# Vector-engine semaphore count in the group-norm step of the retention output, after the attention norm's scale was deferred

A Trainium2 kernel in raw Bass, reviewed for correctness before it was run.

## The reference

~~~python
import math
import jax, jax.numpy as jnp
from jax import lax
import numpy as np
D_MODEL = 1024
BATCH = 1
SEQ = 512
DEPTH = 1
CONV_WIDTH = D_MODEL // 2
CONV_KERNEL = 31
N_HEADS = 8
HEAD_DIM = 64
ATT_WIDTH = N_HEADS * HEAD_DIM
N_BRANCH = 2
D_FF = -(-8 * D_MODEL // (3 * 256)) * 256
IN_COLS = 2 * CONV_WIDTH + 3 * ATT_WIDTH + N_BRANCH * D_MODEL
Q_BLOCK = 128
EPS = 1e-6
def rmsnorm(x, g):
    xf = x.astype(jnp.float32)
    y = xf * lax.rsqrt(jnp.mean(xf * xf, axis=-1, keepdims=True) + EPS)
    return (y * g.astype(jnp.float32)).astype(x.dtype)
def layernorm(x, g, b):
    xf = x.astype(jnp.float32)
    mu = jnp.mean(xf, axis=-1, keepdims=True)
    xc = xf - mu
    y = xc * lax.rsqrt(jnp.mean(xc * xc, axis=-1, keepdims=True) + EPS)
    return (y * g.astype(jnp.float32) + b.astype(jnp.float32)).astype(x.dtype)
def causal_depthwise_conv(u, w, b):
    ch = u.shape[-1]
    y = lax.conv_general_dilated(
        u, w[:, None, :].astype(u.dtype), window_strides=(1,), padding=[(CONV_KERNEL - 1, 0)],
        dimension_numbers=("NWC", "WIO", "NWC"), feature_group_count=ch)
    return y + b
def stick_breaking_attention(q, k, v):
    s_len = q.shape[1]
    scale = 1.0 / math.sqrt(q.shape[-1])
    qf = q.astype(jnp.float32) * scale
    kf = k.astype(jnp.float32)
    vf = v.astype(jnp.float32)
    outs = []
    for start in range(0, s_len, Q_BLOCK):
        end = start + Q_BLOCK
        z = jnp.einsum("bqhd,bkhd->bhqk", qf[:, start:end], kf[:, :end])
        t_idx = start + jnp.arange(Q_BLOCK)[:, None]
        s_idx = jnp.arange(end)[None, :]
        causal = s_idx < t_idx
        log_keep = jnp.where(causal, jax.nn.log_sigmoid(-z), 0.0)
        log_after = lax.cumsum(log_keep, axis=3, reverse=True) - log_keep
        a = jnp.where(causal, jnp.exp(jax.nn.log_sigmoid(z) + log_after), 0.0)
        outs.append(jnp.einsum("bhqk,bkhd->bqhd", a, vf[:, :end]))
    return jnp.concatenate(outs, axis=1).astype(q.dtype)
def hybrid_mixer(h, w_in, conv_w, conv_b, conv_ln_g, conv_ln_b, w_conv_out, w_att_out, w_o):
    b, s, _ = h.shape
    proj = h @ w_in
    glu_in, qkv, gates = jnp.split(proj, [2 * CONV_WIDTH, 2 * CONV_WIDTH + 3 * ATT_WIDTH], axis=-1)
    u_val, u_gate = jnp.split(glu_in, 2, axis=-1)
    u = u_val * jax.nn.sigmoid(u_gate)
    u = causal_depthwise_conv(u, conv_w, conv_b)
    u = jax.nn.silu(layernorm(u, conv_ln_g, conv_ln_b))
    y_conv = u @ w_conv_out
    qkv = qkv.reshape(b, s, 3, N_HEADS, HEAD_DIM)
    o = stick_breaking_attention(qkv[:, :, 0], qkv[:, :, 1], qkv[:, :, 2])
    y_att = o.reshape(b, s, ATT_WIDTH) @ w_att_out
    g_conv, g_att = jnp.split(gates, 2, axis=-1)
    merged = jax.nn.sigmoid(g_conv) * y_conv + jax.nn.sigmoid(g_att) * y_att
    return merged @ w_o
def swiglu_ffn(h, w_ffn_in, w_ffn_out):
    gate, up = jnp.split(h @ w_ffn_in, 2, axis=-1)
    return (jax.nn.silu(gate) * up) @ w_ffn_out
def _normal(k, shape, scale):
    return jax.random.normal(k, shape, jnp.float32) * scale
def first_inputs(seed: int = 0) -> dict:
    key = jax.random.key(seed)
    ks = jax.random.split(key, 20)
    D = D_MODEL
    return {
        "x": _normal(ks[0], (BATCH, SEQ, D), 1.0),
        "c": _normal(ks[1], (BATCH, D), 1.0),
        "ada_w": _normal(ks[2], (DEPTH, D, 6 * D), D ** -0.5),
        "ada_b": _normal(ks[3], (DEPTH, 6 * D), 0.02),
        "pre_mix_g": 1.0 + _normal(ks[4], (DEPTH, D), 0.02),
        "post_mix_g": 1.0 + _normal(ks[5], (DEPTH, D), 0.02),
        "pre_ffn_g": 1.0 + _normal(ks[6], (DEPTH, D), 0.02),
        "post_ffn_g": 1.0 + _normal(ks[7], (DEPTH, D), 0.02),
        "w_in": _normal(ks[8], (DEPTH, D, IN_COLS), D ** -0.5),
        "conv_w": _normal(ks[9], (DEPTH, CONV_KERNEL, CONV_WIDTH), CONV_KERNEL ** -0.5),
        "conv_b": _normal(ks[10], (DEPTH, CONV_WIDTH), 0.02),
        "conv_ln_g": 1.0 + _normal(ks[11], (DEPTH, CONV_WIDTH), 0.02),
        "conv_ln_b": _normal(ks[12], (DEPTH, CONV_WIDTH), 0.02),
        "w_conv_out": _normal(ks[13], (DEPTH, CONV_WIDTH, D), CONV_WIDTH ** -0.5),
        "w_att_out": _normal(ks[14], (DEPTH, ATT_WIDTH, D), ATT_WIDTH ** -0.5),
        "w_o": _normal(ks[15], (DEPTH, D, D), D ** -0.5),
        "w_ffn_in": _normal(ks[16], (DEPTH, D, 2 * D_FF), D ** -0.5),
        "w_ffn_out": _normal(ks[17], (DEPTH, D_FF, D), D_FF ** -0.5),
    }
def first_block(x, c, ada_w, ada_b, pre_mix_g, post_mix_g, pre_ffn_g, post_ffn_g, w_in, conv_w, conv_b,
              conv_ln_g, conv_ln_b, w_conv_out, w_att_out, w_o, w_ffn_in, w_ffn_out):
    c_act = jax.nn.silu(c)
    for l in range(DEPTH):
        mod = c_act @ ada_w[l] + ada_b[l]
        sh1, sc1, ga1, sh2, sc2, ga2 = [m[:, None, :] for m in jnp.split(mod, 6, axis=-1)]
        h = rmsnorm(x, pre_mix_g[l]) * (1.0 + sc1) + sh1
        y = hybrid_mixer(h, w_in[l], conv_w[l], conv_b[l], conv_ln_g[l], conv_ln_b[l],
                         w_conv_out[l], w_att_out[l], w_o[l])
        x = x + ga1 * rmsnorm(y, post_mix_g[l])
        h = rmsnorm(x, pre_ffn_g[l]) * (1.0 + sc2) + sh2
        y = swiglu_ffn(h, w_ffn_in[l], w_ffn_out[l])
        x = x + ga2 * rmsnorm(y, post_ffn_g[l])
    return x
RET_HEADS = 8
RET_HEAD_DIM = 64
RET_WIDTH = RET_HEADS * RET_HEAD_DIM
RET_CHUNK = 128
MLA_HEADS = 8
MLA_NOPE_DIM = 64
MLA_ROPE_DIM = 32
MLA_V_DIM = 64
MLA_Q_RANK = 256
MLA_KV_RANK = 128
MLA_WIDTH = MLA_HEADS * MLA_V_DIM
MIX_WIDTH = RET_WIDTH + MLA_WIDTH
IN_WIDTH = 4 * RET_WIDTH + MLA_Q_RANK + MLA_KV_RANK + MLA_ROPE_DIM
D_FF_2 = 2816
CONV_WIDTH_2 = 3
ROPE_BASE = 10000.0
def rms_norm(x, w):
    xf = x.astype(jnp.float32)
    y = xf * lax.rsqrt(jnp.mean(xf * xf, axis=-1, keepdims=True) + EPS)
    return (y * w.astype(jnp.float32)).astype(x.dtype)
def rope(x, positions):
    d = x.shape[-1]
    inv_freq = ROPE_BASE ** (-jnp.arange(0, d, 2, dtype=jnp.float32) / d)
    ang = positions.astype(jnp.float32)[..., None] * inv_freq
    if x.ndim == 4:
        ang = ang[:, :, None, :]
    cos, sin = jnp.cos(ang), jnp.sin(ang)
    xf = x.astype(jnp.float32)
    x1, x2 = xf[..., : d // 2], xf[..., d // 2:]
    return jnp.concatenate([x1 * cos - x2 * sin, x1 * sin + x2 * cos], axis=-1).astype(x.dtype)
def retention(q, k, v):
    B, S, H, dk = q.shape
    dv = v.shape[-1]
    C = RET_CHUNK
    N = S // C
    log_gamma = jnp.log1p(-jnp.power(2.0, -5.0 - jnp.arange(H, dtype=jnp.float32)))
    qc = q.astype(jnp.float32).reshape(B, N, C, H, dk)
    kc = k.astype(jnp.float32).reshape(B, N, C, H, dk)
    vc = v.astype(jnp.float32).reshape(B, N, C, H, dv)
    idx = jnp.arange(C, dtype=jnp.float32)
    diff = idx[:, None] - idx[None, :]
    decay_mask = jnp.where(diff >= 0, jnp.exp(log_gamma[:, None, None] * jnp.maximum(diff, 0.0)), 0.0)
    scores = jnp.einsum('bnihd,bnjhd->bnhij', qc, kc) * decay_mask
    o_inner = jnp.einsum('bnhij,bnjhe->bnihe', scores, vc)
    zeta = jnp.exp(log_gamma[:, None] * (C - 1.0 - idx))
    chunk_states = jnp.einsum('bnjhd,hj,bnjhe->nbhde', kc, zeta, vc)
    chunk_decay = jnp.exp(log_gamma * C)[None, :, None, None]
    def step(R, s_n):
        return chunk_decay * R + s_n, R
    _, r_prev = lax.scan(step, jnp.zeros((B, H, dk, dv), jnp.float32), chunk_states)
    r_prev = jnp.moveaxis(r_prev, 0, 1)
    xi = jnp.exp(log_gamma[:, None] * (idx + 1.0))
    o_cross = jnp.einsum('bnihd,bnhde,hi->bnihe', qc, r_prev, xi)
    return (o_inner + o_cross).reshape(B, S, H, dv)
def retention_group(q, k, v, g, positions, gn_w):
    B, S, _ = q.shape
    q = rope(q.reshape(B, S, RET_HEADS, RET_HEAD_DIM), positions)
    k = rope(k.reshape(B, S, RET_HEADS, RET_HEAD_DIM), positions) * (RET_HEAD_DIM ** -0.5)
    v = v.reshape(B, S, RET_HEADS, RET_HEAD_DIM)
    o = retention(q, k, v)
    mu = jnp.mean(o, axis=-1, keepdims=True)
    var = jnp.mean(jnp.square(o - mu), axis=-1, keepdims=True)
    o = ((o - mu) * lax.rsqrt(var + EPS)).reshape(B, S, RET_WIDTH) * gn_w.astype(jnp.float32)
    return (jax.nn.silu(g.astype(jnp.float32)) * o).astype(g.dtype)
def mla_group(c_q, c_kv, k_pe, positions, q_norm_w, w_uq, kv_norm_w, w_ukv):
    B, S, _ = c_q.shape
    H = MLA_HEADS
    q = jnp.einsum('bsr,rf->bsf', rms_norm(c_q, q_norm_w), w_uq).reshape(B, S, H, MLA_NOPE_DIM + MLA_ROPE_DIM)
    q_nope = q[..., :MLA_NOPE_DIM]
    q_pe = rope(q[..., MLA_NOPE_DIM:], positions)
    kv = jnp.einsum('bsr,rf->bsf', rms_norm(c_kv, kv_norm_w), w_ukv).reshape(B, S, H, MLA_NOPE_DIM + MLA_V_DIM)
    k_nope = kv[..., :MLA_NOPE_DIM]
    v = kv[..., MLA_NOPE_DIM:]
    k_pe = rope(k_pe, positions)
    scale = (MLA_NOPE_DIM + MLA_ROPE_DIM) ** -0.5
    N = S // Q_BLOCK
    qn_b = jnp.moveaxis(q_nope.reshape(B, N, Q_BLOCK, H, MLA_NOPE_DIM), 1, 0)
    qp_b = jnp.moveaxis(q_pe.reshape(B, N, Q_BLOCK, H, MLA_ROPE_DIM), 1, 0)
    key_pos = jnp.arange(S)
    neg = jnp.finfo(jnp.float32).min
    def block(args):
        qn, qp, blk = args
        s = (jnp.einsum('bqhd,bkhd->bhqk', qn, k_nope)
             + jnp.einsum('bqhr,bkr->bhqk', qp, k_pe)).astype(jnp.float32) * scale
        q_pos = blk * Q_BLOCK + jnp.arange(Q_BLOCK)
        s = jnp.where(key_pos[None, :] <= q_pos[:, None], s, neg)
        p = jax.nn.softmax(s, axis=-1).astype(v.dtype)
        return jnp.einsum('bhqk,bkhd->bqhd', p, v)
    o = lax.map(block, (qn_b, qp_b, jnp.arange(N)))
    return jnp.moveaxis(o, 0, 1).reshape(B, S, MLA_WIDTH)
def conv_ffn(h, w_up, conv_w, conv_b, w_down):
    S = h.shape[1]
    u = jnp.einsum('bsd,df->bsf', h, w_up)
    up = jnp.pad(u, ((0, 0), (CONV_WIDTH_2 - 1, 0), (0, 0)))
    u = conv_b + sum(conv_w[j] * up[:, j:j + S] for j in range(CONV_WIDTH_2))
    gate, val = u[..., :D_FF_2], u[..., D_FF_2:]
    return jnp.einsum('bsf,fd->bsd', jax.nn.silu(gate) * val, w_down)
def second_inputs(seed: int = 0) -> dict:
    key = jax.random.key(seed)
    ks = jax.random.split(key, 20)
    f32 = jnp.float32
    def nrm(k, shape, fan_in):
        return jax.random.normal(k, shape, f32) * (fan_in ** -0.5)
    def gain(k, shape):
        return 1.0 + 0.02 * jax.random.normal(k, shape, f32)
    x = jax.random.normal(ks[0], (BATCH, SEQ, D_MODEL), f32)
    offset = jax.random.randint(ks[1], (BATCH, 1), 0, 4096, dtype=jnp.int32)
    positions = (offset + jnp.arange(SEQ, dtype=jnp.int32)[None, :]).astype(jnp.int32)
    return {
        "x": x,
        "positions": positions,
        "attn_norm_w": gain(ks[2], (DEPTH, D_MODEL)),
        "w_in": nrm(ks[3], (DEPTH, D_MODEL, IN_WIDTH), D_MODEL),
        "ret_gn_w": gain(ks[4], (DEPTH, RET_WIDTH)),
        "mla_q_norm_w": gain(ks[5], (DEPTH, MLA_Q_RANK)),
        "w_uq": nrm(ks[6], (DEPTH, MLA_Q_RANK, MLA_HEADS * (MLA_NOPE_DIM + MLA_ROPE_DIM)), MLA_Q_RANK),
        "mla_kv_norm_w": gain(ks[7], (DEPTH, MLA_KV_RANK)),
        "w_ukv": nrm(ks[8], (DEPTH, MLA_KV_RANK, MLA_HEADS * (MLA_NOPE_DIM + MLA_V_DIM)), MLA_KV_RANK),
        "w_out": nrm(ks[9], (DEPTH, MIX_WIDTH, D_MODEL), MIX_WIDTH),
        "ffn_norm_w": gain(ks[10], (DEPTH, D_MODEL)),
        "w_up": nrm(ks[11], (DEPTH, D_MODEL, 2 * D_FF_2), D_MODEL),
        "conv_w": nrm(ks[12], (DEPTH, CONV_WIDTH_2, 2 * D_FF_2), CONV_WIDTH_2),
        "conv_b": 0.01 * jax.random.normal(ks[13], (DEPTH, 2 * D_FF_2), f32),
        "w_down": nrm(ks[14], (DEPTH, D_FF_2, D_MODEL), D_FF_2),
        "final_norm_w": gain(ks[15], (D_MODEL,)),
    }
def second_block(x, positions, attn_norm_w, w_in, ret_gn_w, mla_q_norm_w, w_uq, mla_kv_norm_w, w_ukv,
              w_out, ffn_norm_w, w_up, conv_w, conv_b, w_down, final_norm_w):
    splits = np.cumsum([RET_WIDTH, RET_WIDTH, RET_WIDTH, RET_WIDTH, MLA_Q_RANK, MLA_KV_RANK]).tolist()
    for l in range(DEPTH):
        h = rms_norm(x, attn_norm_w[l])
        proj = jnp.einsum('bsd,df->bsf', h, w_in[l])
        r_q, r_k, r_v, r_g, c_q, c_kv, k_pe = jnp.split(proj, splits, axis=-1)
        y_ret = retention_group(r_q, r_k, r_v, r_g, positions, ret_gn_w[l])
        y_mla = mla_group(c_q, c_kv, k_pe, positions, mla_q_norm_w[l], w_uq[l],
                          mla_kv_norm_w[l], w_ukv[l])
        mixed = jnp.concatenate([y_ret, y_mla.astype(y_ret.dtype)], axis=-1)
        x = x + jnp.einsum('bsm,md->bsd', mixed, w_out[l])
        x = x + conv_ffn(rms_norm(x, ffn_norm_w[l]), w_up[l], conv_w[l], conv_b[l], w_down[l])
    return rms_norm(x, final_norm_w)
def setup_inputs(seed=0):
    out = dict(first_inputs(seed))
    for name, value in second_inputs(seed + 1).items():
        if name != "x":
            out[name + "_2"] = value
    return out
def reference(
    x, c, ada_w, ada_b, pre_mix_g, post_mix_g, pre_ffn_g, post_ffn_g, w_in, conv_w, conv_b,
    conv_ln_g, conv_ln_b, w_conv_out, w_att_out, w_o, w_ffn_in, w_ffn_out, positions_2,
    attn_norm_w_2, w_in_2, ret_gn_w_2, mla_q_norm_w_2, w_uq_2, mla_kv_norm_w_2, w_ukv_2,
    w_out_2, ffn_norm_w_2, w_up_2, conv_w_2, conv_b_2, w_down_2, final_norm_w_2,
):
    x = first_block(
        x, c, ada_w, ada_b, pre_mix_g, post_mix_g, pre_ffn_g, post_ffn_g, w_in, conv_w, conv_b,
        conv_ln_g, conv_ln_b, w_conv_out, w_att_out, w_o, w_ffn_in, w_ffn_out,
    )
    return second_block(
        x, positions_2, attn_norm_w_2, w_in_2, ret_gn_w_2, mla_q_norm_w_2, w_uq_2,
        mla_kv_norm_w_2, w_ukv_2, w_out_2, ffn_norm_w_2, w_up_2, conv_w_2, conv_b_2, w_down_2,
        final_norm_w_2,
    )
_drawn_inputs = setup_inputs
def setup_inputs(seed=0):
    import zlib
    import numpy as np
    out = dict(_drawn_inputs(seed))
    spreads = {}
    factors = {'pre_mix_g': 3.869,
     'post_mix_g': 3.693,
     'pre_ffn_g': 3.872,
     'post_ffn_g': 5.016,
     'conv_b': 4.258,
     'conv_ln_g': 6.907,
     'conv_ln_b': 7.653,
     'attn_norm_w_2': 3.933,
     'ret_gn_w_2': 8.0,
     'mla_q_norm_w_2': 8.0,
     'mla_kv_norm_w_2': 8.0,
     'ffn_norm_w_2': 13.995,
     'conv_b_2': 27.351,
     'final_norm_w_2': 8.355}
    for name, (base, spread) in spreads.items():
        noise = np.random.default_rng([zlib.crc32(name.encode()), seed]).standard_normal(out[name].shape)
        drawn = base * np.exp(spread * noise) if base else spread * noise
        out[name] = __import__('jax').numpy.asarray(drawn.astype(out[name].dtype))
    for name, factor in factors.items():
        out[name] = (out[name] * factor).astype(out[name].dtype)
    return out
~~~

## The kernel before

This version deadlocked:

~~~text
DeadlockException: Deadlock detected!
simulate(): machine quiescent with 34 timeline(s) still parked — deadlock:
  core 0 I-10619: parked on SemWait { wait: SyncWait { sync_type: semaphore, id: 136, ant_name: Some("sq_done"), wait_mode: sem_ge_imm, wait_value: Some(48), wait_reg: None }, receive_overhead_ns: 8 }
  core 0 I-4280: parked on DeviceAcquire { device: Engine { engine: PE, component: WAIT_STAGE }, role: OTHER, parts: DeviceParts { mask: 65535, mode: 0 } }
  core 0 I-4280: parked on SemWait { wait: SyncWait { sync_type: semaphore, id: 208, ant_name: Some("gn_sq"), wait_mode: sem_ge_imm, wait_value: Some(2), wait_reg: None }, receive_overhead_ns: 29 }
  core 0 I-4281: parked on DeviceAcquire { device: Engine { engine: PE, component: WAIT_STAGE }, role: OTHER, parts: DeviceParts { mask: 65535, mode: 0 } }
  core 0 I-4282: parked on DeviceAcquire { device: Engine { engine: PE, component: WAIT_STAGE }, role: OTHER, parts: DeviceParts { mask: 65535, mode: 0 } }
  core 0 I-4283: parked on DeviceAcquire { device: Engine { engine: PE, component: WAIT_STAGE }, role: OTHER, parts: DeviceParts { mask: 65535, mode: 0 } }
  core 0 I-4284: parked on DeviceAcquire { device: Engine { engine: PE, component: WAIT_STAGE }, role: OTHER, parts: DeviceParts { mask: 65535, mode: 0 } }
  core 0 I-4285: parked on DeviceAcquire { device: Engine { engine: PE, component: WAIT_STAGE }, role: OTHER, parts: DeviceParts { mask: 65535, mode: 0 } }
[cut]
~~~

Parts that the change does not touch are left out, as marked.

~~~python
from contextlib import ExitStack
import numpy as np
import concourse.bass as bass
from concourse import mybir
F32 = mybir.dt.float32
F32R = mybir.dt.float32r
I32 = mybir.dt.int32
ACT = mybir.ActivationFunctionType
ALU = mybir.AluOpType
AX = mybir.AxisListType
P = 128
S = 512
D = 1024
DC = D // P
FF = 2816
FC = FF // P
HEADS = 8
PAIRS = HEADS // 2
HD = 64
QB = S // P
EPS = 1e-6
MLA_SCALE = (64 + 32) ** -0.5
NEG = -1e30
TAPS = 32
PAD = TAPS - 1
STAGES = [
# ... lines 27 to 33 left out
FFN_PARTS = [8, 8, 6]
PART_AT = [0, 8, 16]
ADA_FIRST = 16
ADA_REST = 6 * DC - ADA_FIRST
SCALE_SUMS = [1, 2, 3, 4, 5, 6, 7]
SHIFT_SUMS = [1, 2, 3, 4, 5, 6]
VECTORS = [("c", DC), ("ada_b", 6 * DC), ("pre_mix_g", DC), ("post_mix_g", DC), ("pre_ffn_g", DC), ("post_ffn_g", DC),
# ... lines 41 to 43 left out
VEC, N_VEC = {}, 0
# ... lines 45 to 47 left out
MATS = ["ident", "tri", "ones_neg", "mask_kq", "mask_qk", "ones", "block_mean"]
SMALL = {"eps": 0, "freq_ret": 1, "sign_ret": 2, "freq_mla": 3, "sign_mla": 4, "log_gamma": 5}
N_SMALL = 16
BLOCK_AT = [0, 512, 1024, 896]
BLOCK_W = [S - kb * P for kb in range(QB)]
ZW = 1280
ROW_AT = [896, 1024, 512, 0]
ROW_W = [(t + 1) * P for t in range(QB)]
HALVES = [(0, 512), (512, ZW)]
NORMS = {}
# ... lines 58 to 62 left out
ADDED_NORMS = ["pre_mix", "conv_ln", "post_mix", "post_ffn", "attn2", "ffn2", "final"]
MADE = {"pre_mix": 0, "conv": 8, "pre_ffn": 12, "attn2": 20, "lat": 28, "gn": 31, "ffn2": 35}
MAGIC = 1.5 * 2.0 ** 23
TWO_PI = [6.28125, float(np.float32(0.0019350051879882812)), 2 * np.pi - 6.28125 - float(np.float32(0.0019350051879882812))]
PI = float(np.nextafter(np.float32(np.pi), np.float32(0)))
# ... lines 68 to 70 left out
def plan():
# ... lines 72 to 78 left out
    return out
def normed(m):
    return m + 1 - (DC if m >= MADE["lat"] else 0)
def positive(v):
    return not isinstance(v, int) or v > 0
def build(nc, dram, out):
# ... lines 85 to 103 left out
    BASE = off[0]
    ROOM = 229344 - BASE
# ... lines 106 to 156 left out
    names = """in_const in_mats in_round in_vec in_x0 in_x1 in_lag in_pos ada_f0 ada_f1 ada_f2 ada_f3 ada_f4 ada_f5 ada_f6 ada_f7 ada_a0 ada_a1 raw_full0 raw_full1
        rounded c_act ada0_prod ada0_tree shift0_sum ada0_step scale0_sum mod0_cols mod0_done gain_first pads gain_done
        w_hi_done w_lo_done tile_done group_free
        sq_done sum_done stat_done ms_done rs_done tn_done hf_done made_hi made_lo upd_step x_even x_odd
        ada_step ada_sum mod_cols mod_done
        sig_done tap
# ... lines 163 to 171 left out
    with ExitStack() as ctx:
        sem = {n: ctx.enter_context(nc.semaphore(n)) for n in names}
        psum = ctx.enter_context(nc.psum_tensor("psum", [P, 8 * S], F32))
# ... lines 175 to 257 left out
        def _(pe):
# ... lines 259 to 273 left out
            PASSES = 3
# ... lines 275 to 532 left out
        def _(act):
            A = nc.scalar.activation
# ... lines 535 to 591 left out
            def made(m, dst, shift=None, func=None):
                src = t_n[m % 2]
                act.wait_ge(sem["tn_done"], normed(m))
                if func is not None:
                    if m >= 2:
# ... lines 597 to 861 left out
            def queries(i, s, k, ahead):
# ... lines 863 to 866 left out
                if k:
                    act.wait_ge(sem["tn_done"], normed(m - 1))
                rstd(1.0, lambda: act.wait_ge(sem["gn_var"], k + 1), load=(k == 0))
                act.wait_ge(sem["gn_y"], k + 1)
# ... lines 871 to 953 left out
        def _(dve):
# ... lines 955 to 989 left out
            def normalised(m, src, g):
                stt(t_n[m % 2][:, :], src, g, rs[:, :], ALU.mult, ALU.mult).then_inc(sem["tn_done"], 1)
            def made(m0, n, src, g, dst_hi, dst_lo, shift=None, silu=False):
                for c in range(n + 1):
# ... lines 994 to 1155 left out
                    dve.wait_ge(sem["rs_done"], 2)
                    made(MADE["conv"], 4, convolved, lambda c: col("conv_ln_g", c), h_hi, h_lo, silu=True)
                    ahead()
                dve.wait_ge(sem["gate_sig"], 1)
                arrived(st["att_out"], k, 0)
                tt(gates[:, DC + 2 * k, :], gates[:, DC + 2 * k, :], bank[2 * s], ALU.mult)
                arrived(st["att_out"], k, 1)
                free(st["att_out"], k, lambda: tt(gates[:, DC + 2 * k + 1, :], gates[:, DC + 2 * k + 1, :], bank[2 * s + 1], ALU.mult))
            run(st["att_out"], gate_att)
            dve.wait_ge(sem["mod_cols"], ADA_REST)
            tt(mod[:, 2 * DC:], mod_ps[:, 2 * DC:], col("ada_b", 2 * DC, 4 * DC), ALU.add).then_inc(sem["mod_done"], 1)
            dve.wait_ge(sem["mod_done"], 1)
            tt(gain[:, 1, :], mod[:, 2 * DC:3 * DC], col("post_mix_g", 0, DC), ALU.mult).then_inc(sem["gain_done"], 1)
            stt(gain[:, 2, :], mod[:, 4 * DC:5 * DC], 1.0, col("pre_ffn_g", 0, DC), ALU.add, ALU.mult).then_inc(sem["gain_done"], 1)
            tt(gain[:, 3, :], mod[:, 5 * DC:6 * DC], col("post_ffn_g", 0, DC), ALU.mult).then_inc(sem["gain_done"], 1)
            def merged(i, s, k, ahead):
                ahead()
                dve.wait_ge(sem["gate_sig"], 2)
                for t in range(2):
                    n = 2 * k + t
                    arrived(st["conv_out"], k, t)
                    gate = lambda: tt(gates[:, n, :], gates[:, n, :], bank[2 * s + t], ALU.mult)
                    if t == 0:
                        gate().then_inc(sem["merge_m"], 1)
                        dve.wait_ge(sem["merge_m"], k + 1)
                    else:
                        free(st["conv_out"], k, gate)
                        freed(st["conv_out"], k)
                    tt(gates[:, n, :], gates[:, n, :], gates[:, DC + n, :], ALU.add).then_inc(sem["mid_f"], 1)
                for t in range(2):
                    n = 2 * k + t
                    dve.wait_ge(sem["mid_hi_done"], n + 1)
                    less(mid_lo[:, n, :], gates[:, n, :], mid_hi[:, n, :]).then_inc(sem["mid_lo_done"], 1)
            def add_normed(first, g, low=None):
                for c in range(DC + 1):
                    if c < DC:
                        if c >= 2:
                            dve.wait_ge(sem["x_odd" if c % 2 else "x_even"], first // 2 + c // 2)
                        stt(t_n[c % 2][:, :], y[:, c, :], gain[:, g, c:c + 1], rs[:, :], ALU.mult, ALU.mult).then_inc(sem["upd_step"], 1)
                    if c % 2:
                        dve.wait_ge(sem["upd_step"], first + c)
                        tt(x[:, c - 1, :], x[:, c - 1, :], t_n[0][:, :], ALU.add).then_inc(sem["x_even"], 1)
                        if low and c > 1:
                            low(c - 3)
                            low(c - 2)
                dve.wait_ge(sem["x_even"], first // 2 + DC // 2)
                dve.wait_ge(sem["x_odd"], first // 2 + DC // 2)
            run(st["conv_out"], merged)
            run(st["mix_out"], lambda i, s, k, ahead: ahead())
            dve.wait_ge(sem["gain_done"], 3)
            dve.wait_ge(sem["rs_done"], 3)
            add_normed(0, 1)
            dve.wait_ge(sem["rs_done"], 4)
            made(MADE["pre_ffn"], DC, lambda c: x[:, c, :], lambda c: gain[:, 2, c:c + 1], h_hi, h_lo,
                 lambda c: mod[:, 3 * DC + c:3 * DC + c + 1])
            def mid_low(m, k, s):
                dve.wait_ge(sem["mid_hi_done"], m + 1)
                less(chunk(mid_lo, k), act_p[s][:, :], chunk(mid_hi, k)).then_inc(sem["mid_lo_done"], 1)
            def gated(stage, part):
                def evac(i, s, k, ahead):
                    ahead()
                    dve.wait_ge(sem["mid_silu"], PART_AT[part] + k + 1)
                    arrived(stage, k, 1)
                    free(stage, k, lambda: tt(act_p[s][:, :], act_a[s][:, :], bank[2 * s + 1], ALU.mult))
                    mid_low(DC + PART_AT[part] + k, k, s)
                return evac
            def add_to(dst, stage):
                def evac(i, s, k, ahead):
                    ahead()
                    arrived(stage, k, 0)
                    tt(dst[:, 2 * k, :], dst[:, 2 * k, :], bank[2 * s], ALU.add)
                    arrived(stage, k, 1)
                    free(stage, k, lambda: tt(dst[:, 2 * k + 1, :], dst[:, 2 * k + 1, :], bank[2 * s + 1], ALU.add))
                return evac
            for r in range(3):
                run(st[f"ffn_in{r}"], gated(st[f"ffn_in{r}"], r))
                run(st[f"ffn_out{r}"], add_to(y, st[f"ffn_out{r}"]) if r else (lambda i, s, k, ahead: ahead()))
            dve.wait_ge(sem["rs_done"], 5)
            def gained_low(c):
                dve.wait_ge(sem["made_hi"], MADE["attn2"] + c + 1)
                stt(h_lo[:, c, :], x[:, c, :], col("attn_norm_w_2", c), h_hi[:, c, :].bitcast(F32), ALU.mult, ALU.subtract
                    ).then_inc(sem["made_lo"], 1)
            add_normed(DC, 3, gained_low)
            for c in range(DC - 2, DC):
                gained_low(c)
            def rotary(i, s, k, ahead):
                ahead()
                if k == 0:
                    dve.wait_ge(sem["trig"], 4)
                    dve.wait_ge(sem["rs_done"], 6)
                    for table in (cos_ret, sin_ret):
                        tt(table[:, :], table[:, :], rs_attn[:, :], ALU.mult).then_inc(sem["rs_tables"], 1)
                    dve.wait_ge(sem["rs_tables"], 2)
                elif k == 1:
                    tt(pair_v(t_n[0][:, :]), pair_v(rs_attn[:, :]), ident[:, :].unsqueeze(1).to_broadcast([P, QB, P]), ALU.mult
                       ).then_inc(sem["rs_diag"], 1)
                for t in range(2):
                    n = 2 * k + t
                    if n >= 2:
                        dve.wait_ge(sem["rp_done"], n - 1)
                    dve.wait_ge(sem["sw_done"], n + 1)
                    turn = lambda: tt(rope_t[t][:, :], bank[2 * s + t], cos_ret[:, :], ALU.mult)
                    if t == 0:
                        turn().then_inc(sem["rope_m"], 1)
                    else:
                        free(st["ret_qk"], k, turn)
                    tt(swapped[t][:, :], swapped[t][:, :], sin_ret[:, :], ALU.mult).then_inc(sem["rope_s"], 1)
                    if t == 0:
                        dve.wait_ge(sem["rope_m"], k + 1)
                    else:
                        freed(st["ret_qk"], k)
                    dve.wait_ge(sem["rope_s"], n + 1)
                    tt(rqk[:, n, :], rope_t[t][:, :], swapped[t][:, :], ALU.add).then_inc(sem["rp_done"], 1)
            only_ahead = lambda i, s, k, ahead: ahead()
            run(st["ret_qk"], rotary)
            dve.wait_ge(sem["rs_diag"], 1)
            nc.vector.reduce_sum(rs_col, pair_v(t_n[0][:, :]), AX.X).then_inc(sem["rs_col"], 1)
            run(st["ret_val"], only_ahead)
            def key_rope():
                ps = bank[2 * 1 + 1]
                arrived(st["latent"], 1, 1)
                tt(rope_t[0][64:96, :], ps[64:96, :], cos_mla[64:96, :], ALU.mult).then_inc(sem["rope_m"], 1)
                free(st["latent"], 1, lambda: tt(rope_t[1][64:96, :], ps[96:128, :], sin_mla[96:128, :], ALU.mult))
                freed(st["latent"], 1)
                dve.wait_ge(sem["rope_m"], PAIRS + 1)
                tt(kpe[64:96, :], rope_t[0][64:96, :], rope_t[1][64:96, :], ALU.add).then_inc(sem["kpe_raw"], 1)
                dve.wait_ge(sem["kpe_raw"], 1)
                tt(kpe[64:96, :], kpe[64:96, :], rs_attn[64:96, :], ALU.mult).then_inc(sem["kpe_done"], 1)
            def beside(n):
                stage, k, t = st["latent" if n < 4 else "ret_gate"], n // 2 % 2, n % 2
                if n == 3:
                    return key_rope()
                arrived(stage, k, t)
                dst = lat[:, n, :] if n < 4 else rgate[:, n - 4, :]
                out_of = lambda: tt(dst, bank[n % 4], rs_attn[:, :], ALU.mult)
                if t:
                    free(stage, k, out_of)
                else:
                    out_of().then_inc(sem["lat_done" if n < 4 else "gate_raw"], 1)
            def ret_pair(i0):
                def evac(_, slot, k, ahead):
                    i = i0 + k
                    for s in range(2):
                        n = 2 * i + s
                        dve.wait_ge(sem["dec_done"], n + 1)
                        dve.wait_ge(sem["rz_done"], n + 1)
                        if n:
                            dve.wait_ge(sem["rp_lo"], n)
                        for kb in range(QB):
                            a, w = BLOCK_AT[kb], BLOCK_W[kb]
                            last = tt(rp[:, a:a + w], z[:, a:a + w], decay[n % 4][:, 0:w], ALU.mult)
                        last.then_inc(sem["rp_f"], 1)
                        if s == 0:
                            stage_v(i, PAIRS, rv_rows)
                        dve.wait_ge(sem["rp_hi"], n + 1)
                        less(t_lo[:, :], rp[:, :], t_hi[:, :]).then_inc(sem["rp_lo"], 1)
                        if s == 0:
                            ahead()
                        elif i < PAIRS - 1:
                            stage_qk(i + 1, PAIRS, rqk, rqk)
                        beside(n)
                return evac
            dve.wait_ge(sem["rp_done"], 2 * PAIRS)
            stage_qk(0, PAIRS, rqk, rqk)
            run(st["latent"], ret_pair(0))
            run(st["ret_gate"], ret_pair(2))
            dve.wait_ge(sem["rs_done"], 7)
            made(MADE["lat"], 1, lambda c: lat[:, 2, :], lambda c: col("mla_kv_norm_w_2"), lat_hi[:, 2:3], lat_lo[:, 2:3])
            dve.wait_ge(sem["rs_done"], 8)
            dve.wait_ge(sem["made_lo"], MADE["lat"] + 1)
            made(MADE["lat"] + 1, 2, lambda c: lat[:, c, :], lambda c: col("mla_q_norm_w_2", c), lat_hi, lat_lo)
            run(st["up_v"], only_ahead)
            dve.wait_ge(sem["ro_evac"], HEADS)
            def rotate(k):
                c, s = PAIRS - 1 - k, k % 2
                for t in range(2):
                    h = 2 * k + t
                    dve.wait_ge(sem["mq_done"], h + 1)
                    if h:
                        dve.wait_ge(sem["qrope_done"], h)
                    tt(rope_t[0][64:96, :], bank[2 * s + t][64:96, :], cos_mla[64:96, :], ALU.mult).then_inc(sem["rope_m"], 1)
                    turn = lambda: tt(rope_t[1][64:96, :], bank[2 * s + t][96:128, :], sin_mla[96:128, :], ALU.mult)
                    if t == 0:
                        turn().then_inc(sem["rope_s"], 1)
                        dve.wait_ge(sem["rope_s"], 2 * PAIRS + k + 1)
                    else:
                        free(st["up_q"], k, turn)
                        freed(st["up_q"], k)
                    dve.wait_ge(sem["rope_m"], 1 + PAIRS + h + 1)
                    tt(mq[64:96, 2 * c + t, :], rope_t[0][64:96, :], rope_t[1][64:96, :], ALU.add).then_inc(sem["qrope_done"], 1)
            def queries(i, s, k, ahead):
                m, c = MADE["gn"] + k, PAIRS - 1 - k
                dve.wait_ge(sem["gn_mean"], k + 1)
                tt(rqk[:, c, :], rqk[:, c, :], o_ps, ALU.subtract).then_inc(sem["gn_xc"], 1)
                ahead()
                if k:
                    rotate(k - 1)
                dve.wait_ge(sem["gn_xc"], k + 1)
                dve.wait_ge(sem["rs_done"], 8 + k + 1)
                normalised(m, rqk[:, c, :], col("ret_gn_w_2", c))
                dve.wait_ge(sem["tn_done"], m + 1)
                tt(h_f[m % 2][:, :], t_n[m % 2][:, :], rgate[:, c, :], ALU.mult).then_inc(sem["gn_y"], 1)
                dve.wait_ge(sem["made_hi"], m + 1)
                less(h_lo[:, c, :], h_f[m % 2][:, :], h_hi[:, c, :]).then_inc(sem["made_lo"], 1)
                if k == PAIRS - 1:
                    rotate(k)
            run(st["up_q"], queries)
            run(st["up_k"], only_ahead)
            dve.wait_ge(sem["qrope_done"], HEADS)
            def mla_qk(i, s):
                dve.wait_ge(sem["mqk_hi"], 4 * i + 2 * s + 1)
                less(m_lo[0:96, s, :], chunk(mq, 2 * i + s, slice(0, 96)), m_hi[0:96, s, :]).then_inc(sem["mqk_lo"], 1)
                dve.wait_ge(sem["mqk_hi"], 4 * i + 2 * s + 2)
                less(m_lo[0:HD, 2 + s, :], chunk(mk, 2 * i + s, slice(0, HD)), m_hi[0:HD, 2 + s, :]).then_inc(sem["mqk_lo"], 1)
            def mla_v(i):
                dve.wait_ge(sem["mv_hi"], i + 1)
                less(pair_v(m_lo[:, 4, :]), mv_rows[:, :, bass.ds(P * i, P)], pair_v(m_hi[:, 4, :])).then_inc(sem["mv_lo"], 1)
            def mla_max(i, s):
                n = 2 * i + s
                dve.wait_ge(sem["mz_done"], n + 1)
                for t in range(QB):
                    a, w = ROW_AT[t], ROW_W[t]
                    last = nc.vector.reduce_max(row_stat[:, s, t:t + 1], z2[s][:, a:a + w], AX.X)
                last.then_inc(sem["mx_done"], 1)
                dve.wait_ge(sem["mx_done"], n + 1)
                ts(row_stat[:, s, 4:8], row_stat[:, s, 0:4], -MLA_SCALE, None, ALU.mult).then_inc(sem["nmx_done"], 1)
            def mla_norm(i, s):
                n = 2 * i + s
                dve.wait_ge(sem["mp_done"], n + 1)
                nc.vector.reciprocal(row_stat[:, s, 12:16], row_stat[:, s, 8:12]).then_inc(sem["rcp_done"], 1)
                dve.wait_ge(sem["rcp_done"], n + 1)
                for t in range(QB):
                    a, w = ROW_AT[t], ROW_W[t]
                    last = ts(mp[s][:, a:a + w], mp[s][:, a:a + w], row_stat[:, s, 12 + t:13 + t], None, ALU.mult)
                last.then_inc(sem["pn_done"], 1)
            def mla_low(i, s):
                dve.wait_ge(sem["mth"], 2 * i + s + 1)
                less(mt_lo[s][:, :], z2[s][:, 0:ZW], r_hi[s][:, :]).then_inc(sem["mtl"], 1)
            def mla_period(i, first=False, final=False):
                mla_max(i, 0)
                if not first:
                    mla_low(i - 1, 1)
                mla_norm(i, 0)
                if not final:
                    mla_qk(i + 1, 0)
                mla_max(i, 1)
                mla_low(i, 0)
                mla_norm(i, 1)
                if not final:
                    mla_qk(i + 1, 1)
                mla_v(i)
            for s in range(2):
                dve.wait_ge(sem["kst_hi"], s + 1)
                less(m_lo[64:96, 2 + s, :], kpe[64:96, :], m_hi[64:96, 2 + s, :]).then_inc(sem["kst_lo"], 1)
                mla_qk(0, s)
            mla_period(0, first=True)
            with dve.Fori(1, PAIRS - 1) as i:
                mla_period(i)
            mla_period(PAIRS - 1, final=True)
            mla_low(PAIRS - 1, 1)
            for c in range(PAIRS):
                dve.wait_ge(sem["mos_hi"], c + 1)
                less(h_lo[:, 4 + c, :], mq[:, 2 * c, :], h_hi[:, 4 + c, :]).then_inc(sem["mos_lo"], 1)
            run(st["mix_out2"], add_to(x, st["mix_out2"]))
            freed(st["mix_out2"], 3)
            dve.wait_ge(sem["rs_done"], 13)
            made(MADE["ffn2"], DC, lambda c: x[:, c, :], lambda c: col("ffn_norm_w_2", c), h_hi, h_lo)
            def conv_gated(stage, part):
                def evac(i, s, k, ahead):
                    c0 = PART_AT[part] + k
                    ahead()
                    for t, buf in ((0, act_a[s]), (1, act_b[s])):
                        tap = lambda back: stt(buf[:, back:], bank[2 * s + t][:, 0:S - back],
                                               col("conv_w_2", ((2 - back) * 2 + t) * FC + c0), buf[:, back:], ALU.mult, ALU.add)
                        dve.wait_ge(sem["ident_done"], 2 * c0 + t + 1)
                        tap(1).then_inc(sem["conv2"], 1)
                        dve.wait_ge(sem["conv2"], 2 * c0 + t + 1)
                        if t == 0:
                            tap(2).then_inc(sem["silu_arg"], 1)
                        else:
                            free(stage, k, lambda: tap(2))
                    freed(stage, k)
                    dve.wait_ge(sem["mid_silu"], FC + c0 + 1)
                    tt(act_p[s][:, :], act_a[s][:, :], act_b[s][:, :], ALU.mult).then_inc(sem["mid_f"], 1)
                    mid_low(DC + FC + c0, k, s)
                return evac
            for r in range(3):
                run(st[f"up{r}"], conv_gated(st[f"up{r}"], r))
                run(st[f"down{r}"], add_to(x, st[f"down{r}"]))
            freed(st["down2"], 3)
            dve.wait_ge(sem["rs_done"], 14)
            for k in range(DC):
                stt(y[:, k, :], x[:, k, :], col("final_norm_w_2", k), rs[:, :], ALU.mult, ALU.mult).then_inc(sem["fin_done"], 1)
        @block.gpsimd
        def _(pool):
            tt, ts = nc.gpsimd.tensor_tensor, nc.gpsimd.tensor_scalar
            def sums(name, ahead=None):
                e, q0, n = NORMS[name]
                for q in range(q0, q0 + n):
                    if ahead:
                        ahead(q - q0)
                    pool.wait_ge(sem["sq_done"], q + 1)
                    if q == q0:
                        if e:
                            pool.wait_ge(sem["stat_done"], ADDED_NORMS.index(name))
                        last = nc.gpsimd.tensor_copy(sq_sum[:, :], sq[q % 2][:, :])
                    else:
                        pool.wait_ge(sem["sum_done"], q)
                        last = tt(sq_sum[:, :], sq_sum[:, :], sq[q % 2][:, :], ALU.add)
                    last.then_inc(sem["sum_done"], 1)
            def ada_tile(a, slot, half):
                r = ada_raw[slot]
                pool.wait_ge(ada_full[slot], 16 * (half + 1))
                tt(r[:, :, :], r[:, :, :], c_act[:, :].unsqueeze(2).to_broadcast([P, 8, P]), ALU.mult).then_inc(sem["ada_step"], 1)
                for k, n in enumerate((4, 2, 1)):
                    pool.wait_ge(sem["ada_step"], 3 * a + k + 1)
                    if n > 1:
                        tt(r[:, 0:n], r[:, 0:n], r[:, n:2 * n], ALU.add).then_inc(sem["ada_step"], 1)
                if positive(a - 1):
                    pool.wait_ge(sem["mod_cols"], a - 1)
                tt(ada_acc[slot][:, :], r[:, 0, :], r[:, 1, :], ALU.add).then_inc(sem["ada_sum"], 1)
            for a, c in enumerate(SHIFT_SUMS):
                r = ada_first[:, 2 * c]
                pool.wait_ge(sem["ada0_prod"], a + 1)
                for j, n in enumerate((4, 2, 1)):
                    if j:
                        pool.wait_ge(sem["ada0_tree"], 2 * a + j)
                    tt(r[:, 0:n], r[:, 0:n], r[:, n:2 * n], ALU.add).then_inc(sem["ada0_tree" if n > 1 else "shift0_sum"], 1)
            pool.wait_ge(sem["mod0_cols"], 4)
            ada_tile(0, 0, 0)
            ada_tile(1, 1, 0)
            with pool.Fori(1, ADA_REST // 2) as i:
                ada_tile(2 * i, 0, i)
                ada_tile(2 * i + 1, 1, i)
            for name in ["conv_ln", "post_mix"]:
                sums(name)
            def add_odd(first, c):
                pool.wait_ge(sem["upd_step"], first + c + 1)
                tt(x[:, c, :], x[:, c, :], t_n[1][:, :], ALU.add).then_inc(sem["x_odd"], 1)
            for c in range(1, DC, 2):
                add_odd(0, c)
            steps = [0]
            def step(ins):
                ins.then_inc(sem["ang_step"], 1)
                steps[0] += 1
                pool.wait_ge(sem["ang_step"], steps[0])
            pool.wait_ge(sem["in_pos"], 16)
            step(nc.gpsimd.tensor_copy(pos_f[:, :], pos_i[:, :]))
            for kind, sin_t, cos_t in (("ret", sin_ret, cos_ret), ("mla", sin_mla, cos_mla)):
                step(ts(angle[:, :], pos_f[:, :], scol("freq_" + kind), None, ALU.mult))
                step(ts(turns[:, :], angle[:, :], 1 / (2 * np.pi), MAGIC, ALU.mult, ALU.add))
                step(ts(turns[:, :], turns[:, :], MAGIC, None, ALU.subtract))
                for part in TWO_PI:
                    step(ts(sin_t[:, :], turns[:, :], part, None, ALU.mult))
                    step(tt(angle[:, :], angle[:, :], sin_t[:, :], ALU.subtract))
                step(ts(angle[:, :], angle[:, :], PI, -PI, ALU.min, ALU.max))
                ts(sin_t[:, :], angle[:, :], scol("sign_" + kind), None, ALU.mult).then_inc(sem["ang_arg"], 1)
                step(ts(turns[:, :], angle[:, :], 0.0, None, ALU.max))
                step(ts(angle[:, :], angle[:, :], 0.0, None, ALU.min))
                step(tt(turns[:, :], turns[:, :], angle[:, :], ALU.subtract))
                ts(cos_t[:, :], turns[:, :], -1.0, float(np.float32(np.pi / 2)), ALU.mult, ALU.add).then_inc(sem["ang_arg"], 1)
            sums("post_ffn")
            sums("attn2", lambda c: add_odd(DC, 1 if c == 0 else c + 2) if c == 0 or c % 2 and c < DC - 2 else None)
            for name in ["ffn2", "final"]:
                sums(name)
def packed(vectors):
    return np.ascontiguousarray(np.concatenate([v.reshape(-1, P).T for v in vectors], axis=1))
def shape_constants():
    p, f = np.arange(P)[:, None], np.arange(P)[None, :]
    mats = {"ident": p == f, "tri": -1.0 * (p >= f), "ones_neg": -np.ones((P, P)), "mask_kq": NEG * (p >= f),
            "mask_qk": NEG * (f > p), "ones": np.ones((P, P)), "block_mean": (p // HD == f // HD) / HD}
    j = np.arange(P)
    small = np.zeros((P, N_SMALL), np.float32)
    small[:, SMALL["eps"]] = EPS
    small[:, SMALL["freq_ret"]] = 10000.0 ** (-2.0 * (j % 32) / 64)
    small[:, SMALL["sign_ret"]] = np.where(j % 64 < 32, -1, 1)
    small[:, SMALL["freq_mla"]] = 10000.0 ** (-2.0 * (j % 16) / 32)
    small[:, SMALL["sign_mla"]] = np.where(j % 32 < 16, -1, 1)
    small[:, SMALL["log_gamma"]:SMALL["log_gamma"] + HEADS] = np.log1p(-2.0 ** (-5.0 - np.arange(HEADS)))
    lag = np.where(np.arange(S)[None, :] >= p, np.arange(S)[None, :] - p, 1e9)
    return np.stack([mats[n] for n in MATS], axis=1).astype(np.float32), small, lag.astype(np.float32)
def grouped(w, groups):
    rows, cols = w.shape
    return np.ascontiguousarray(w.reshape(rows // P, P, groups, 256).transpose(2, 1, 0, 3).reshape(groups, P, -1))
def stage_weights(a):
    def halves(w, width, first, n):
        return np.concatenate([w[:, half * width + P * c:half * width + P * c + P] for c in range(first, first + n) for half in range(2)], axis=1)
    w_in, w_in2 = a["w_in"][0], a["w_in_2"][0]
    w_uq = a["w_uq_2"][0].reshape(-1, HEADS, 96)
    w_ukv = a["w_ukv_2"][0].reshape(-1, HEADS, P)
    rope = w_in2[:, 2432:2464]
    out = {"glu": halves(w_in[:, 0:1024], 512, 0, 4), "qk": w_in[:, 1024:2048], "val": w_in[:, 2048:2560], "gate": w_in[:, 2560:],
           "att_out": a["w_att_out"][0], "conv_out": a["w_conv_out"][0], "mix_out": a["w_o"][0],
           "latent": np.concatenate([w_in2[:, 2048:2432], rope, rope, rope, rope[:, 16:], rope[:, :16]], axis=1),
           "ret_qk": w_in2[:, 0:1024], "ret_val": w_in2[:, 1024:1536], "ret_gate": w_in2[:, 1536:2048],
           "up_v": w_ukv[:, :, 64:].reshape(P, -1), "up_k": w_ukv[:, :, :64].reshape(P, -1),
           "up_q": np.concatenate([w_uq, w_uq[:, :, 80:96], w_uq[:, :, 64:80]], axis=2).reshape(256, PAIRS, -1)[:, ::-1].reshape(256, -1), "mix_out2": a["w_out_2"][0]}
    for r, n in enumerate(FFN_PARTS):
        rows = slice(PART_AT[r] * P, (PART_AT[r] + n) * P)
        out[f"ffn_in{r}"] = halves(a["w_ffn_in"][0], FF, PART_AT[r], n)
        out[f"ffn_out{r}"] = a["w_ffn_out"][0][rows]
# ... lines 1557 to 1559 left out
def kernel(**inputs):
# ... lines 1561 to 1573 left out
    dram = {name: nc.dram_tensor(name, v.shape, mybir.dt.from_np(v.dtype), kind="ExternalInput").ap() for name, v in arrays.items()}
    out = nc.dram_tensor("out", (P, DC, S), F32, kind="ExternalOutput").ap()
# ... lines 1576 to 1580 left out
~~~

## The change

The second block's attention norm no longer goes through `normalised`. The gained input is split directly and its reciprocal root is applied later through the rotary tables, `rs_col` and `rs_attn`, so `tn_done` receives eight fewer increments from `MADE["lat"]` onwards. The function `normed(m)` gives the true count for chunk `m`. The change makes the vector engine's wait in `queries` use that count, as the scalar engine's waits already do.

~~~diff
--- before.py
+++ after.py
@@ -1352,9 +1352,9 @@
                     rotate(k - 1)
                 dve.wait_ge(sem["gn_xc"], k + 1)
                 dve.wait_ge(sem["rs_done"], 8 + k + 1)
                 normalised(m, rqk[:, c, :], col("ret_gn_w_2", c))
-                dve.wait_ge(sem["tn_done"], m + 1)
+                dve.wait_ge(sem["tn_done"], normed(m))
                 tt(h_f[m % 2][:, :], t_n[m % 2][:, :], rgate[:, c, :], ALU.mult).then_inc(sem["gn_y"], 1)
                 dve.wait_ge(sem["made_hi"], m + 1)
                 less(h_lo[:, c, :], h_f[m % 2][:, :], h_hi[:, c, :]).then_inc(sem["made_lo"], 1)
                 if k == PAIRS - 1:
~~~

## The check

The check is the build for the chip, then a run in the instruction-level simulator with its race detector on. The run must end, and the outputs must be finite and agree with the reference within bounds. The ways it can end:

A. it passes
B. a data race: two accesses to the same memory (SBUF, PSUM or DRAM) that nothing orders, a PSUM bank conflict among them
C. a semaphore race: a wait that different increments can meet, or an increment or clear that is not ordered with a wait and can change what the wait sees
D. deadlock or hang: instructions wait on each other for ever, whether the build finds the cycle, the simulator stops, or the run times out
E. NaN or inf turns up in an output or on the way
F. wrong values: finite, but they differ from the reference by more than the check allows
G. a read of memory that was never written or still holds another tile's data, or an access out of bounds
H. the build refuses the kernel: no space, an operand or instruction that the hardware rules do not allow, or a check of the builder such as low-precision accumulation
I. the chip stops the program with an error

## The review, before the run

**The count that changed.** `tn_done` is incremented only in `normalised`, once per chunk. Chunks arrive as pre_mix 8, conv 4, pre_ffn 8, lat 3, gn 4, ffn2 8. The eight attn2 chunks (m = 20..27) are skipped: `gained_low` builds `h_lo` from `x` and `h_hi` without `t_n`. After pre_ffn the semaphore stands at 20, and after lat at 23. The gn chunks m = 31..34 take it to 24, 25, 26 and 27.

`normed(m)` returns m + 1 - 8, which is 24..27. The old wait asked for 32..35, which this engine could not reach while it stood at that wait. The reported state fits: with the vector engine stopped at k = 0, PE waits for `gn_sq` 2 and Pool waits for `sq_done` 48.

**Is the new wait strong enough?** The value equals the count just after this trip's `normalised`. Only the vector engine increments it, in program order, so no other increment can meet the wait early. It orders the write of `t_n[m % 2]` before the `tt` into `h_f`. The Trainium skill's VectorE page says that a same-engine read after write needs such a semaphore.

**Other users of the count.** The scalar engine's `made` waits `normed(m)`. Its `queries` waits `normed(m - 1)` for k > 0 before `rs` is overwritten, giving 24, 25 and 26. The vector engine's `made` is partly hidden, but its lat calls already ran at m = 28..30 before the stop. The ffn2 call takes the same form, with no shift and no silu.

**Counts that keep attn2.** `made_hi` and `made_lo` still include the eight chunks. `gained_low` waits `MADE["attn2"] + c + 1` and increments `made_lo`. Hence `made_hi >= m + 1` in `queries` and `made_lo >= MADE["lat"] + 1` are rightly unshifted.

**Buffers in the loop.**
- `t_n[m % 2]` is reused two trips later. Its reader is the vector `tt`, whose `gn_y` increment releases the scalar rounding, and the vector engine then waits for `made_hi`.
- `h_f[m % 2]` is read by the scalar engine and by `less`. The `made_hi` wait closes the first, and the next trip's `tn_done` wait, met by a `normalised` issued after that `less`, closes the second.
- `rs` for trip k + 1 is held back by `normed(m - 1)`. For k = 0 the scalar `made` of m = 30 has already waited for the last lat read.
- `h_hi[c]` and `h_lo[c]` take over the attn2 input. The vector engine passed every `ret_gate` arrival before this stage, and the scalar write waits for `gn_y`.

**Later rotary counts.** `rope_m` is 4 from `rotary` plus 1 from `key_rope`, then one per head: `1 + PAIRS + h + 1` is right. `rope_s` is 8, then one per pair: `2 * PAIRS + k + 1` is right. `mq_done` keeps the two readers of a query bank apart. `rs_done` runs 9..12 for gn, then 13 for ffn2 and 14 for final.

**Pool after the release.** `sq_done` 48 is the first ffn2 square: 44 squares through attn2, 3 for lat, then ffn2. `stat_done` for ffn2 is index 5, with five added norms before it. The lat increments of `sum_done` lie in hidden lines.

**Numerics of the deferral.** Queries and keys each carry `rs_attn` through the scaled tables. Values carry it as `rs_col`, from a diagonal product and row sum. `lat`, `rgate` and `kpe` multiply by it directly. Each projection therefore gets the factor once, before the latent norms and their epsilon. The unscaled hi/lo split loses no relative precision.

**Least trust.** Everything after the first gn trip has not run in this version: the remaining gn trips, the MLA loop, mix_out2 and the convolution FFN. The final comparison has also never judged the deferred scale. Hidden placement of `rs_attn` and `rs_col`, and the hidden PE waits around `o_ps`, could still hold a fault. No visible line shows one.

Chances: A 0.70, B 0.08, C 0.02, D 0.08, E 0.01, F 0.08, G 0.02, H 0.005, I 0.005.

Forecast: A

## The result

The version passed the check.

## Why

**The wait that changed.** `normalised` is the only visible place that increments `tn_done`, once per chunk, and it stands on the vector engine's queue. By the `MADE` table, pre_mix, conv and pre_ffn give 8 + 4 + 8 = 20. The attn2 chunks 20 to 27 go through `gained_low`, which increments `made_lo` and not `tn_done`. The three lat chunks bring the count to 23, and the gn chunks 31 to 34 bring it to 24, 25, 26 and 27.

`normed(m)` subtracts `DC` from m + 1 when `m >= MADE["lat"]`, so the new wait asks for 24, 25, 26 and 27. Each value is met by the `normalised(m, rqk[:, c, :], col("ret_gn_w_2", c))` one line above it, and by nothing earlier.

**What the earlier version shows.** At k = 0 the old line `dve.wait_ge(sem["tn_done"], m + 1)` asked for 32 while the count was 24. In code order the waiter comes first. The increments that could raise the count to 32 come later on the same queue: three more gn chunks reach 27, and only the ffn2 call would go beyond that. The vector engine therefore waited for its own later instructions.

The printed part of the message shows PE parked on `gn_sq` 2 and another instruction parked on `sq_done` 48, both consistent with a stop in the first gn trip. It does not show the vector engine's own wait. The two versions settle it: this one line differs, and the run goes from deadlock to pass.

**Strength of the wait.** It orders the write of `t_n[m % 2]` before the `tt` into `h_f[m % 2]`. A slip to `normed(m - 1)` would ask for 23 at k = 0, which the lat chunks had already reached. The read would then be unordered with the write in front of it (not run). One more than `normed(m)` would stop again at k = 0, at 25 against 24 (not run).

**The neighbouring counts must stay unshifted.** `dve.wait_ge(sem["made_hi"], m + 1)` looks like the old faulty line but is right. `gained_low` waits for `MADE["attn2"] + c + 1`, so attn2 still counts in `made_hi`, which stands at 31 after lat. Putting `normed(m)` there would ask for 24, already met, and `less` could read `h_hi` before it was written for this chunk (not run).

**Reuse of `rs`.** On the scalar engine, `act.wait_ge(sem["tn_done"], normed(m - 1))` stands before the next `rstd` for k > 0. It gives 24, 25 and 26, one for each finished read of `rs`. The vector engine's `dve.wait_ge(sem["rs_done"], 8 + k + 1)` then asks for 9 to 12, and the ffn2 call asks for 13, so the numbers join without a gap.

**The deferred scale.** `rs_attn` enters once per projection: through the tables for queries and keys, through `rs_col` for values (its use lies in omitted lines), and by direct products for `lat`, `rgate` and `kpe`. That the outputs agree with the reference supports this for the inputs tested.

**Not settled.** Most of the body of `made`, the entries of `NORMS`, the PE waits around `o_ps` and the consumers of `rs_col` lie in omitted lines. The pass covers them as a whole but does not explain them one by one.

## On a chip

The Trainium skill's page "ScalarE: Activation LUTs" describes the ScalarE functions as table fits with error budgets, 400 ULP for exp for example. The new wait is also needed on the chip, since the skill's VectorE page reports stale reads between consecutive vector instructions without a semaphore. No chip run is shown.

## The review in hindsight

The forecast was right. The deciding step was to count `tn_done` by contributor instead of by chunk index: 20 before attn2, 23 after lat, then 24 to 27 for gn, against the old 32 to 35 and the new 24 to 27. The review also asked the opposite question, whether the lower value could be met too early. It closed that with the remark that only the vector engine increments the semaphore, in program order. Checking that `made_hi` and `made_lo` still include attn2 closed the most likely over-correction.

One flaw is worth marking. The sentence "44 squares through attn2, 3 for lat, then ffn2" is stated as a count, though the entries of `NORMS` are omitted and no visible line states the squares per norm. The figure agrees with the parked `sq_done` 48 and with eight squares for each of five full-width norms and four for conv, so it was an inference and should have been marked so. It did not carry the forecast.

## What to carry to other kernels

When a group of chunks stops going through a helper that increments a semaphore, recount every wait on that semaphore on every engine from the real contributors, not from the chunk index. Then check the other side: the corrected value must not be one that a chunk earlier than the one waited for has already reached. Semaphores that still count the skipped group must keep their old numbers, even where the wait lines look alike.
